# A change to a kernel

A Trainium2 kernel in Tile for eight cores. Each change is traced through the code before it is run; then its result is given, and at the end why.

## The inputs

From the reference program:

~~~python
D_MODEL = 1024
BATCH = 1
SEQ = 128
DEPTH = 2
DEC_BATCH = 1
DEC_SEQ = 512
PAST_LEN = 128
GRID_W = 64
MIX_W = D_MODEL
N_HEADS = 4
QK_DIM = 64
V_DIM = 2 * QK_DIM
ATTN_W = N_HEADS * V_DIM
F_GROUPS = 4
F_CH = (MIX_W - ATTN_W) // F_GROUPS
FOURIER_W = F_GROUPS * F_CH
QK_W = N_HEADS * 2 * QK_DIM
IN_W = 2 * QK_W + ATTN_W + FOURIER_W
ROPE_THETA = 10000.0
Q_BLOCK = 128
D_FF = 2816
N_EXPERTS = 8
TOP_K = 2
D_FF_E = 1024
N_DENSE = (DEPTH + 1) // 2
N_MOE = DEPTH // 2
N_MOD = 6
EPS = 1e-6
kernel_name = "hybrid_diffattn_fnet_prefix_dit_step"
_drawn_inputs = setup_float32
def setup_float32(seed: int = 0) -> dict:
    key = jax.random.key(0)
    ks = jax.random.split(key, 24)
    D = D_MODEL
    def nrm(k, shape, s):
        return jax.random.normal(k, shape, jnp.float32) * s
    return {
        "x_prompt": nrm(ks[0], (BATCH, SEQ, D), 1.0),
        "x_sample": nrm(ks[1], (DEC_BATCH, DEC_SEQ, D), 1.0),
        "cache_k": nrm(ks[2], (DEC_BATCH, DEPTH, PAST_LEN, N_HEADS, 2, QK_DIM), 1.0),
        "cache_v": nrm(ks[3], (DEC_BATCH, DEPTH, PAST_LEN, N_HEADS, V_DIM), 1.0),
        "c": nrm(ks[4], (DEC_BATCH, D), 1.0),
        "c_ctx": nrm(ks[5], (D,), 1.0),
        "g_attn_pre": 1.0 + nrm(ks[6], (DEPTH, D), 0.05),
        "g_attn_post": 1.0 + nrm(ks[7], (DEPTH, D), 0.05),
        "g_ffn_pre": 1.0 + nrm(ks[8], (DEPTH, D), 0.05),
        "g_ffn_post": 1.0 + nrm(ks[9], (DEPTH, D), 0.05),
        "w_ada": nrm(ks[10], (DEPTH, D, N_MOD * D), 0.5 * D ** -0.5),
        "b_ada": nrm(ks[11], (DEPTH, N_MOD * D), 0.01),
        "w_in": nrm(ks[12], (DEPTH, D, IN_W), D ** -0.5),
        "lam_params": nrm(ks[13], (DEPTH, 4, QK_DIM), 0.1),
        "g_subln": 1.0 + nrm(ks[14], (DEPTH, V_DIM), 0.05),
        "w_fnet": nrm(ks[15], (DEPTH, F_GROUPS, F_CH, F_CH), F_CH ** -0.5),
        "w_out": nrm(ks[16], (DEPTH, MIX_W, D), MIX_W ** -0.5),
        "w_gate": nrm(ks[17], (N_DENSE, D, D_FF), D ** -0.5),
        "w_up": nrm(ks[18], (N_DENSE, D, D_FF), D ** -0.5),
        "w_down": nrm(ks[19], (N_DENSE, D_FF, D), D_FF ** -0.5),
        "w_router": nrm(ks[20], (N_MOE, D, N_EXPERTS), D ** -0.5),
        "e_gate": nrm(ks[21], (N_MOE, N_EXPERTS, D, D_FF_E), D ** -0.5),
        "e_up": nrm(ks[22], (N_MOE, N_EXPERTS, D, D_FF_E), D ** -0.5),
        "e_down": nrm(ks[23], (N_MOE, N_EXPERTS, D_FF_E, D), D_FF_E ** -0.5),
    }
def setup_float32(seed=0):
    import zlib
    import numpy as np
    out = dict(_drawn_inputs(seed))
    spreads = {}
    factors = {}
    for name, (base, spread) in spreads.items():
        noise = np.random.default_rng([zlib.crc32(name.encode()), seed]).standard_normal(out[name].shape)
        drawn = base * np.exp(spread * noise) if base else spread * noise
        out[name] = __import__('jax').numpy.asarray(drawn.astype(out[name].dtype))
    for name, factor in factors.items():
        out[name] = (out[name] * factor).astype(out[name].dtype)
    return out
def setup_inputs():
    return {k: jnp.asarray(v).astype(jnp.bfloat16) for k, v in setup_float32(0).items()}
~~~

## The kernel

This version passes the check below. Parts that the changes do not touch are left out, as marked.

~~~python
import math
import numpy as np
import ml_dtypes
import concourse.tile as tile
import concourse.bass as bass
from concourse import mybir
from concourse.libnrt import CoreAddress, logical_to_physical_core_id
from concourse.replica_groups import get_dma_mask_from_physical
from concourse.kernels.custom_comms.mesh import tile_mesh_allgather_device, tile_mesh_alltoall_device
BF = mybir.dt.bfloat16
F32 = mybir.dt.float32
U32 = mybir.dt.uint32
I32 = mybir.dt.int32
AF = mybir.ActivationFunctionType
OP = mybir.AluOpType
AX = mybir.AxisListType
G8 = [list(range(8))]
EPS = 1e-6
CAP = 256
def input_shard_spec():
    ax = ("core_a", "core_b", "hbm")
    return {
        "w_gate": (None, None, ax),
        "w_up": (None, None, ax),
        "w_down": (None, ax, None),
        "e_gate": (None, ax, None, None),
        "e_up": (None, ax, None, None),
        "e_down": (None, ax, None, None),
    }
def _tables():
# ... lines 31 to 39 left out
    cols = np.tile(np.arange(64), 8)
    inv = 1.0 / (10000.0 ** (np.arange(0, 32, 2, dtype=np.float32) / 32))
    def tab(pos):
        ang = pos.astype(np.float32)[:, None] * inv[None, :]
        return np.concatenate([ang, ang], axis=-1)
# ... lines 45 to 48 left out
    R = np.zeros((128, 128))
    for b in range(4):
        for i in range(16):
            R[b * 32 + i, b * 32 + 16 + i] = -1
            R[b * 32 + 16 + i, b * 32 + i] = 1
    ident = np.eye(128)
    cst = np.concatenate([ident, R.T, np.full((128, 128), 1 / 1024), np.full((128, 128), 1 / 128)], 1)
    pc = np.zeros((8, 128, 2), np.float32)
    pc[1::2, :, 0] = 1.0
# ... lines 58 to 62 left out
    mt[:, 256:] = np.arange(CAP)
    f = lambda a: np.ascontiguousarray(a).astype(bf)
    return dict(ft=f(ft), fp=f(fp), fc=f(fc), cs=f(np.stack([cos, sin])), cst=f(cst), pc=pc, mt=f(mt),
                iota=np.tile(np.arange(8, dtype=np.float32), (128, 1)))
def kernel(tc, ins, outs):
    nc = tc.nc
    T = {k: nc.inline_tensor(v, name="tb_" + k) for k, v in _tables().items()}
    pid = nc.sync.partition_id()
    par = pid % 2
    hd = pid // 2
    with tc.sbuf_pool(name="w", bufs=1) as W, tc.sbuf_pool(name="s", bufs=1) as S, \
            tc.sbuf_pool(name="s2", bufs=2) as S2, tc.psum_pool(name="ps", bufs=1) as PS:
        nps = [0]
        def psb(dt=F32, i=None):
            if i is None:
                i = nps[0] % 4
                nps[0] += 1
            return PS.tile([128, 1024 if dt == F32 else 2048], dt, name=f"psb{i}", tag=f"psb{i}")
        dma = nc.sync.dma_start
        def gate(d, *after):
            for i in after:
                tc.add_manual_dep(d.ins, i.ins.name, mybir.DependencyInfo(mybir.DependencyClass.Sync, mybir.DependencyReason.DATA), reason="dma window")
        gates = []
        def gdma(**kw):
            d = nc.sync.dma_start(**kw)
            gate(d, *gates)
            return d
        tab = dict(load=None, users=[])
        def dep(a, b, cls):
            tc.add_manual_dep(a.ins, b.ins.name, mybir.DependencyInfo(cls, mybir.DependencyReason.DATA), reason="act table")
        def after(b, a):
            dep(b, a, mybir.DependencyClass.NoSync)
            return b
        def last_pool():
            return next(i for i in reversed(nc.cur_bb.bb.instructions) if i.engine == mybir.EngineType.Pool)
        def act_table(name):
            t = nc.scalar.preload_act_table_set(name)
            for u in tab["users"]:
                dep(t, u, mybir.DependencyClass.NoSync)
            tab["load"], tab["users"] = t, []
        def act(*a, **kw):
            i = nc.scalar.activation(*a, **kw)
            dep(i, tab["load"], mybir.DependencyClass.NoSync)
            tab["users"].append(i)
            return i
        adma = nc.scalar.dma_start
        crow = W.tile([16, 128], BF, name="crow")
        dma(out=crow[0:8, :], in_=ins["c_ctx"].rearrange("(k p) -> k p", p=128))
        dma(out=crow[8:16, :], in_=ins["c"][0].rearrange("(k p) -> k p", p=128))
        cst = W.tile([128, 512], BF, name="cst")
        cdma = adma(out=cst[:], in_=T["cst"][:, :])
        ident, RT, ones_d, ones_v = cst[:, 0:128], cst[:, 128:256], cst[:, 256:384], cst[:, 384:512]
        wA = W.tile([128, 8, 256], BF, name="wA", tag="wA")
        dma(out=wA[:], in_=ins["w_ada"][0][:, bass.ds(pid * 256, 256)].rearrange("(k p) f -> p k f", p=128))
        rowsA = W.tile([18, 128], BF, name="rowsA")
        adma(out=rowsA[0:16, :], in_=ins["g_attn_pre"].rearrange("l (k p) -> (l k) p", p=128))
        dma(out=rowsA[16:18, :], in_=ins["b_ada"][0, bass.ds(pid * 256, 256)].rearrange("(k p) -> k p", p=128))
        xall = S.tile([128, 5, 1024], BF, name="xall", tag="hn")
        dma(out=xall[:, 0, :], in_=ins["x_prompt"][0])
        for i in range(4):
            dma(out=xall[:, 1 + i, :], in_=ins["x_sample"][0, i * 128:(i + 1) * 128, :])
        rows = W.tile([60, 128], BF, name="rows")
        for j, n in enumerate(("g_attn_post", "g_ffn_pre", "g_ffn_post")):
# ... lines 126 to 131 left out
        def load_win(l, part=(0, 1)):
            if 0 in part:
                w_in.append(W.tile([128, 8, 384], BF, name=f"win{l}", tag=f"win{l}"))
            t = w_in[l]
            src = ins["w_in"][l]
            cols = ((0, 64, pid * 64), (64, 64, pid * 64 + 512), (128, 128, hd * 128 + 1024), (256, 128, hd * 128 + 1536))
            for i, (o, n, s) in enumerate(cols):
                if i // 2 in part:
                    gdma(out=t[:, :, o:o + n], in_=src[:, bass.ds(s, n)].rearrange("(k p) f -> p k f", p=128))
        kc = W.tile([128, 2, 64], BF, name="kc")
        vc = W.tile([128, 2, 128], BF, name="vc")
        cs = W.tile([128, 2, 512], BF, name="cs")
        pc = W.tile([128, 2], F32, name="pc")
        lpt = W.tile([128, 512], BF, name="lpt", tag="lpt")
        def loads_pro():
            load_win(0, (0,))
        def loads_pro2():
            load_win(0, (1,))
            gdma(out=cs[:], in_=T["cs"].rearrange("a p t -> p a t"))
            ckv = ins["cache_k"][0].rearrange("l t h m d -> t l (h m d)")
            cvv = ins["cache_v"][0].rearrange("l t h d -> t l (h d)")
            gdma(out=kc[:], in_=ckv[:, :, bass.ds(pid * 64, 64)])
            gdma(out=vc[:], in_=cvv[:, :, bass.ds(hd * 128, 128)])
            gdma(out=pc[:], in_=T["pc"][bass.ds(pid, 1)].rearrange("a p c -> (a p) c"))
            gdma(out=lpt[:], in_=ins["lam_params"].rearrange("l a d -> (l a d)").partition_broadcast(128))
        w_out = []
        def load_wout(l):
            t = W.tile([128, 8, 1024], BF, name=f"wout{l}", tag="wout")
            for h in (1, 0):
                gdma(out=t[:, 4 * h:4 * h + 4, :], in_=ins["w_out"][l, h * 512:(h + 1) * 512, :].rearrange("(k p) d -> p k d", p=128))
            w_out.append(t)
        def loads_mixer0():
            fT = W.tile([128, 4, 512], BF, name="fT", tag="fT")
            gdma(out=fT[:], in_=T["ft"][bass.ds(par, 1)].rearrange("a (k p) t -> p (a k) t", p=128))
            fP = W.tile([128, 128], BF, name="fP")
            gdma(out=fP[:], in_=T["fp"][bass.ds(par, 1)].rearrange("a p t -> (a p) t"))
            fC = W.tile([128, 128], BF, name="fC")
            gdma(out=fC[:], in_=T["fc"][bass.ds(par, 1)].rearrange("a p t -> (a p) t"))
            wfn = W.tile([128, 2, 128], BF, name="wfn")
            for l in range(2):
                gdma(out=wfn[:, l, :], in_=ins["w_fnet"][l, bass.ds(hd, 1)].rearrange("a p e -> (a p) e"))
            xo = W.tile([80, 1024], BF, name="xo")
            gdma(out=xo[0:16, :], in_=ins["x_prompt"][0, bass.ds(pid * 16, 16), :])
            gdma(out=xo[16:80, :], in_=ins["x_sample"][0, bass.ds(pid * 64, 64), :])
            wBC = W.tile([128, 10240], BF, name="wBC", tag="slA")
            wB = wBC[:, 0:4096].rearrange("p (k f) -> p k f", k=8)
            gdma(out=wB, in_=ins["w_ada"][0][:, bass.ds(pid * 512 + 2048, 512)].rearrange("(k p) f -> p k f", p=128))
            wC = wBC[:, 4096:10240].rearrange("p (k f) -> p k f", k=8)
            load_wout(0)
            wdn = W.tile([128, 8704], BF, name="wdn", tag="slB")
            wg = wdn[:, 0:2816].rearrange("p (k f) -> p k f", k=8)
            gdma(out=wg, in_=ins["w_gate"][0].rearrange("(k p) f -> p k f", p=128))
            wu = wdn[:, 2816:5632].rearrange("p (k f) -> p k f", k=8)
            gdma(out=wu, in_=ins["w_up"][0].rearrange("(k p) f -> p k f", p=128))
            wd = wdn[:, 5632:8704].rearrange("p (k f) -> p k f", k=3)
            return fT, fP, fC, wfn, xo, wB, wC, wg, wu, wd
        def loads_owner0():
            gdma(out=wd[:, 0:2, :], in_=ins["w_down"][0, 0:256, :].rearrange("(k p) d -> p k d", p=128))
            gdma(out=wd[0:96, 2, :], in_=ins["w_down"][0, 256:352, :])
            gdma(out=wC, in_=ins["w_ada"][1][:, bass.ds(pid * 768, 768)].rearrange("(k p) f -> p k f", p=128))
        def loads_ffn0():
            load_win(1)
            wr = W.tile([128, 8, 8], BF, name="wr")
            gdma(out=wr[:], in_=ins["w_router"][0].rearrange("(k p) e -> p k e", p=128))
            sel = W.tile([128, 256 + CAP], BF, name="sel")
            gdma(out=sel[:], in_=T["mt"][:, :])
            iota = W.tile([128, 8], F32, name="iota")
            gdma(out=iota[:], in_=T["iota"][:, :])
            return wr, sel, iota
        def loads_experts(n):
            t = W.tile([128, 8, 1024], BF, name=n, tag={"e_gate": "slA", "e_down": "slB", "e_up": "slC"}[n])
            for h in range(2):
                gdma(out=t[:, 4 * h:4 * h + 4, :], in_=ins[n][0, 0, h * 512:(h + 1) * 512, :].rearrange("(k p) f -> p k f", p=128))
            return t
        epsT = W.tile([128, 1], F32, name="epsT")
        nc.vector.memset(epsT[:], EPS)
        epsT2 = W.tile([128, 1], F32, name="epsT2")
        def warm(n, after, w=512, sync=True, i=None):
            p = psb(i=i)
            for j in range(n):
                m = nc.tensor.matmul(p[:, 0:w], ident, cst[:, 0:w], start=True, stop=True)
                if j == 0:
                    dep(m, after, mybir.DependencyClass.Sync if sync else mybir.DependencyClass.NoSync)
        pcr = psb(BF)
        nc.tensor.transpose(pcr[:, 0:16], crow[:], ident[0:16, 0:16])
        cT = W.tile([128, 2, 8], F32, name="cT")
        nc.vector.tensor_copy(cT[:].rearrange("p a b -> p (a b)"), pcr[:, 0:16])
        ce = W.tile([128, 16], F32, name="ce")
        nc.vector.tensor_scalar(ce[:], cT[:].rearrange("p a b -> p (a b)"), -80.0, None, op0=OP.max)
        act(ce[:], ce[:], AF.Exp, scale=-1.0)
        nc.vector.tensor_scalar(ce[:], ce[:], 1.0, None, op0=OP.add)
        nc.vector.reciprocal(ce[:], ce[:])
        sT = W.tile([128, 4, 8], BF, name="sT")
        warm(10, cdma)
        cv = cT[:].rearrange("p a b -> p (a b)")
        nc.vector.tensor_tensor(cv, cv, ce[:], op=OP.mult)
        nc.vector.tensor_copy(sT[:, 0:2, :].rearrange("p a b -> p (a b)"), cv)
        nc.vector.tensor_tensor(sT[:, 2:4, :].rearrange("p a b -> p (a b)"), cv, sT[:, 0:2, :].rearrange("p a b -> p (a b)"), op=OP.subtract)
        ss = W.tile([128, 5], F32, name="ss")
        junk = S.tile([128, 1024], BF, name="junk", tag="hT")
        rs0 = W.tile([128, 5], F32, name="rs0")
        junk2 = S.tile([128, 1024], BF, name="junk2", tag="e1")
        hS = W.tile([128, 8, 512], BF, name="hS", tag="hS")
        hP = W.tile([128, 8, 128], BF, name="hP")
        G1 = W.tile([128, 8, 2], F32, name="G1")
        def ss_x(i):
            if i % 2 == 0:
                return act(junk[:], xall[:, i, :], AF.Square, accum_out=ss[:, i:i + 1])
            else:
                return nc.vector.scalar_tensor_tensor(junk2[:], xall[:, i, :], 1.0, xall[:, i, :], op0=OP.mult, op1=OP.mult, accum_out=ss[:, i:i + 1])
        ss_x(0)
        s1_ = ss_x(1)
        prow = psb(BF)
        nc.tensor.transpose(prow[:, 0:18], rowsA[:], ident[0:18, 0:18])
        vecA = W.tile([128, 18], F32, name="vecA")
        after(nc.vector.tensor_copy(vecA[:], prow[:, 0:18]), s1_)
        vec = W.tile([128, 60], F32, name="vec")
        def vec_rest():
            p = psb(BF)
            nc.tensor.transpose(p[:, 0:60], rows[:], ident[0:60, 0:60])
            nc.vector.tensor_copy(vec[:], p[:, 0:60])
        def gvec(j, l):
            return vecA[:, 8 * l:8 * l + 8] if j == 0 else vec[:, 16 * j + 8 * l - 16:16 * j + 8 * l - 8]
        def mod_blocks(out, w, n, bias):
            return mod_add(out, mod_mm(w, n), n, bias)
        def mod_mm(w, n):
            p = psb(i=1)
            for i in range(n):
                for k in range(8):
                    nc.tensor.matmul(p[:, 4 * i:4 * i + 4], w[:, k, i * 128:(i + 1) * 128], sT[:, :, k], start=k == 0, stop=k == 7)
            return p
        def mod_add(out, p, n, bias):
            pi = p[:, 0:4 * n].rearrange("p (i c) -> p i c", c=4)
            nc.vector.tensor_tensor(out, pi[:, :, 0:2], bias.unsqueeze(2).broadcast_to([128, n, 2]), op=OP.add)
            return nc.vector.tensor_tensor(out, out, pi[:, :, 2:4], op=OP.add)
        mA = W.tile([128, 2, 2], F32, name="mA")
        gA = mod_blocks(mA[:], wA, 2, vecA[:, 16:18])
        mAr = W.tile([128, 8, 2, 2], F32, name="mAr")
        tile_mesh_allgather_device(tc, mAr[:], mA[:], "R p i c -> S p R i c", replica_groups=G8)
        mA16 = mAr[:].rearrange("p r i c -> p (r i) c")
        loads_pro()
        warm(8, gA)
        prb = W.tile([128, 1], F32, name="prb")
        gates[:] = [nc.gpsimd.tensor_copy(prb[:], mAr[:, 7, 1, 1:2])]
        loads_pro2()
        def rs_x(sl):
            act(rs0[:, sl], ss[:, sl], AF.Ln, bias=epsT[:], scale=1.0 / 1024)
            return act(rs0[:, sl], rs0[:, sl], AF.Exp, scale=-0.5)
        def mul_x(i):
            return nc.vector.tensor_scalar(xall[:, i, :], xall[:, i, :], rs0[:, i:i + 1], None, op0=OP.mult)
        ss_x(2)
        rs_x(slice(0, 2))
        s3_ = ss_x(3)
        after(mul_x(0), s3_)
        m1_ = mul_x(1)
        r23 = rs_x(slice(2, 4))
        g1_ = nc.vector.scalar_tensor_tensor(G1[:], mA16[:, 8:16, :], 1.0, gvec(0, 0).unsqueeze(2).broadcast_to([128, 8, 2]), op0=OP.add, op1=OP.mult)
        after(g1_, m1_)
        after(ss_x(4), r23)
        rs_x(slice(4, 5))
        for i in (2, 3, 4):
            after(mul_x(i), g1_)
        def put_h(o, pw, k, c, on_act):
            if on_act:
                act(o, pw, AF.Identity, scale=G1[:, k, c:c + 1], bias=mA16[:, k, c:c + 1])
            else:
                nc.vector.tensor_scalar(o, pw, G1[:, k, c:c + 1], mA16[:, k, c:c + 1], op0=OP.mult, op1=OP.add)
        for half in range(2):
            p = psb(BF, i=half)
            for k in range(4 * half, 4 * half + 4):
                nc.tensor.transpose(p[:, (k % 4) * 128:(k % 4) * 128 + 128], xall[:, 0, k * 128:(k + 1) * 128], ident)
            for k in range(4 * half, 4 * half + 4):
                put_h(hP[:, k, :], p[:, (k % 4) * 128:(k % 4) * 128 + 128], k, 0, half == 0)
        pq0 = psb(i=0)
        def pq0_mm(k):
            nc.tensor.matmul(pq0[:, 0:512], w_in[0][:, k, 0:128], hS[:, k, :], start=k == 0, stop=k == 7)
        for tag, ks, on_act, qs in ((2, (0, 1), 0, ()), (3, (2, 3), 1, ()), (1, (4, 5), 0, (0, 1)), (2, (6,), 0, (2,)), (3, (7,), 1, (4, 3, 5, 6, 7))):
            p = psb(BF, i=tag)
            for j in range(4):
                for k in ks:
                    nc.tensor.transpose(p[:, (k % 2) * 1024 + j * 128:(k % 2) * 1024 + j * 128 + 128], xall[:, 1 + j, k * 128:(k + 1) * 128], ident)
            for k in ks:
                put_h(hS[:, k, :], p[:, (k % 2) * 1024:(k % 2) * 1024 + 512], k, 1, on_act)
            for k in qs:
                pq0_mm(k)
        vec_rest()
        fT, fP, fC, wfn, xo, wB, wC, wg, wu, wd = loads_mixer0()
        EE = [None, None]
        def expand(name, m, j, g=None, plus1=False):
            v = m[:, 8 * j:8 * j + 8, :]
            E = W.tile([128, 8, 5], F32, name=name)
            if plus1:
                pr = W.tile([128, 8, 2], F32, name=name + "p")
                nc.gpsimd.tensor_scalar(pr[:], v, 1.0, None, op0=OP.add)
                v = pr[:]
            for (a, b), c in (((0, 1), 0), ((1, 5), 1)):
                vb = v[:, :, c:c + 1].broadcast_to([128, 8, b - a])
                if g is None:
                    nc.gpsimd.tensor_copy(E[:, :, a:b], vb)
                else:
                    nc.gpsimd.tensor_tensor(E[:, :, a:b], vb, g.unsqueeze(2).broadcast_to([128, 8, b - a]), op=OP.mult)
            return E
        def q4(v):
            return v.rearrange("p d (g q) -> p d g q", q=16)
        def b4(E, d0, d1):
            return E[:, d0:d1, :].unsqueeze(3).broadcast_to([128, d1 - d0, 5, 16])
        def ada_B():
            m = W.tile([128, 4, 2], F32, name="mB4")
            mod_blocks(m[:], wB, 4, vec[:, 50:54])
            mr = W.tile([128, 8, 4, 2], F32, name="mBr")
            tile_mesh_allgather_device(tc, mr[:], m[:], "R p i c -> S p R i c", replica_groups=G8)
            mB = mr[:].rearrange("p r i c -> p (r i) c")
            EE[0] = dict(ga=expand("ga0", mB, 0, gvec(1, 0)), g2=expand("g20", mB, 2, gvec(2, 0), True),
                         s2=expand("s20", mB, 1), gf=expand("gf0", mB, 3, gvec(3, 0)))
        def ada_C(p):
            m = W.tile([128, 6, 2], F32, name="mC6")
            mod_add(m[:], p, 6, vec[:, 54:60])
            mr = W.tile([128, 8, 6, 2], F32, name="mCr")
            tile_mesh_allgather_device(tc, mr[:], m[:], "R p i c -> S p R i c", replica_groups=G8)
            mC = mr[:].rearrange("p r i c -> p (r i) c")
            EE[1] = dict(g1=expand("g11", mC, 1, gvec(0, 1), True), s1=expand("s11", mC, 0),
                         ga=expand("ga1", mC, 2, gvec(1, 1)), g2=expand("g21", mC, 4, gvec(2, 1), True),
                         s2=expand("s21", mC, 3), gf=expand("gf1", mC, 5, gvec(3, 1)))
        lsc = W.tile([128, 2], F32, name="lsc")
        def lam_calc():
            lpv = lpt[:].rearrange("p (a b d) -> p a b d", b=2, d=64)
            lpp = W.tile([128, 4, 64], F32, name="lpp")
            nc.vector.tensor_tensor(lpp[:], lpv[:, :, 0, :], lpv[:, :, 1, :], op=OP.mult)
            lps = W.tile([128, 4], F32, name="lps")
            nc.vector.tensor_reduce(lps[:], lpp[:], axis=AX.X, op=OP.add)
            act(lps[:], lps[:], AF.Exp)
            for l in range(2):
                li = 0.8 - 0.6 * math.exp(-0.3 * l)
                nc.vector.tensor_tensor(lsc[:, l:l + 1], lps[:, 2 * l + 1:2 * l + 2], lps[:, 2 * l:2 * l + 1], op=OP.subtract)
                nc.vector.tensor_scalar(lsc[:, l:l + 1], lsc[:, l:l + 1], -1.0 - li, None, op0=OP.add)
                nc.vector.tensor_scalar(lsc[:, l:l + 1], lsc[:, l:l + 1], pc[:, 0:1], 1.0, op0=OP.mult, op1=OP.add)
        KT = [W.tile([64, 640], BF, name=f"KT{l}") for l in range(2)]
        MG = [W.tile([128, 128], BF, name=f"MG{l}") for l in range(2)]
        def kt_ctx(p):
            for l in range(2):
                nc.tensor.matmul(p[0:64, 128 * l:128 * l + 128], kc[:, l, :], ident)
                nc.vector.tensor_copy(KT[l][:, 512:640], p[0:64, 128 * l:128 * l + 128])
        def mg_calc(p):
            for l in range(2):
                nc.tensor.matmul(p[:, 256 + 128 * l:384 + 128 * l], fC[:], wfn[:, l, :])
                nc.scalar.copy(MG[l][:], p[:, 256 + 128 * l:384 + 128 * l])
        def v2(t):
            return t[:].rearrange("p (c d) t -> p c (d t)", c=2)
        def pv(p):
            return p[:].rearrange("p (c f) -> p c f", c=2)[:, :, 0:320]
        last_mm = [None]
        def rstd_of(sq, name, n=8, w=80, one=None):
            p = psb()
            for k in range(n):
                last_mm[0] = nc.tensor.matmul(p[:, 0:w], one if one is not None else ones_d, sq[:, k, :], start=k == 0, stop=k == n - 1)
            rl = S2.tile([128, w], F32, name="rl" + name, tag=f"rl{w}")
            rs = S2.tile([128, w], F32, name="rs" + name, tag=f"rs{w}")
            act(rl[:], p[:, 0:w], AF.Ln, bias=epsT[:])
            act(rs[:], rl[:], AF.Exp, scale=-0.5)
            return rs
        VP = ((nc.vector, 0, 6), (nc.gpsimd, 6, 8))
        def bro(rs, n):
            return rs[:].unsqueeze(1).broadcast_to([128, n, 80])
        def post_stats(pieces, GE):
            sq = S2.tile([128, 8, 80], BF, name="sq", tag="sq")
            t = S.tile([128, 8, 80], F32, name="pt", tag="pt")
            for p, d0, d1 in pieces:
                pw = p.rearrange("p (d t) -> p d t", t=80)
                act(sq[:, d0:d1, :], pw, AF.Square)
                nc.vector.tensor_tensor(q4(t[:, d0:d1, :]), q4(pw), b4(GE, d0, d1), op=OP.mult)
            return t, rstd_of(sq, "post")
        s0x = W.tile([128, 80], F32, name="s0x")
        XG = W.tile([128, 8, 80], F32, name="XG")
        def prep_stat(i=None, on_dve=True, sq_on_dve=False):
            sq = S2.tile([128, 8, 80], BF, name="sq", tag="sq")
            if sq_on_dve:
                nc.vector.tensor_tensor(sq[:], xT[:], xT[:], op=OP.mult)
            else:
                act(sq[:], xT[:], AF.Square)
            p = psb(i=i)
            for k in range(8):
                nc.tensor.matmul(p[:, 0:80], ones_d, sq[:, k, :], start=k == 0, stop=k == 7)
            if on_dve:
                nc.vector.tensor_copy(s0x[:], p[:, 0:80])
            else:
                nc.scalar.copy(s0x[:], p[:, 0:80])
        def prep_gain(GE, parts):
            for e, d0, d1 in parts:
                e.tensor_tensor(q4(XG[:, d0:d1, :]), q4(xT[:, d0:d1, :]), b4(GE, d0, d1), op=OP.mult)
        def norm_pair(pieces, GA, GE, SE, out, nwarm, i=None, lo=None, half=None, summed=None, fill=None):
            sq = S2.tile([128, 8, 80], BF, name="sq", tag="sq")
            sw = S.tile([128, 8, 80], BF, name="sw", tag="cat")
            su = S.tile([128, 8, 80], BF, name="su", tag="zT")
            t = S.tile([128, 8, 80], F32, name="pt", tag="pt")
            B = S.tile([128, 8, 80], F32, name="nB")
            st = psb(i=i)
            st2 = psb(i=None if i is None else i + 1)
            def stat(src, o, d0, d1, first, last):
                for k in range(d0, d1):
                    last_mm[0] = nc.tensor.matmul((st2 if o else st)[:, o:o + 80], ones_d, src[:, k, :], start=first and k == 0, stop=last and k == 7)
                    if summed and o == 0 and k == 0:
                        after(last_mm[0], summed)
            q = None
            for p, d0, d1 in pieces:
                pw = p.rearrange("p (d t) -> p d t", t=80)
                nc.vector.tensor_tensor(q4(t[:, d0:d1, :]), q4(pw), b4(GA, d0, d1), op=OP.mult)
                q = act(sq[:, d0:d1, :], pw, AF.Square)
                after(act(sw[:, d0:d1, :], t[:, d0:d1, :], AF.Square), q)
                stat(sq, 0, d0, d1, True, True)
            rl = S2.tile([128, 80], F32, name="rlp", tag="rl80")
            rs = S2.tile([128, 80], F32, name="rsp", tag="rs80")
            iq = S.tile([128, 80], F32, name="iq")
            act(rl[:], st[:, 0:80], AF.Ln, bias=epsT[:])
            act(rs[:], rl[:], AF.Exp, scale=-0.5)
            act(iq[:], rl[:], AF.Exp, scale=-1.0)
            for e, d0, d1 in VP:
                e.tensor_tensor(su[:, d0:d1, :], xT[:, d0:d1, :], t[:, d0:d1, :], op=OP.mult)
                bi = e.tensor_tensor(q4(B[:, d0:d1, :]), q4(t[:, d0:d1, :]), b4(GE, d0, d1), op=OP.mult)
                if e is nc.vector:
                    bv = bi
            stat(su, 160, 0, 8, True, False)
            stat(sw, 80, 0, 8, False, True)
            if fill:
                fill()
            warm(nwarm, last_mm[0], w=256, sync=False)
            v = S.tile([128, 80], F32, name="nv")
            v2_ = S.tile([128, 80], F32, name="nv2")
            after(nc.vector.scalar_tensor_tensor(v[:], st2[:, 160:240], 2.0, rs[:], op0=OP.mult, op1=OP.mult), bv)
            nc.vector.tensor_tensor(v2_[:], st2[:, 80:160], iq[:], op=OP.mult)
            nc.vector.tensor_tensor(v[:], v[:], s0x[:], op=OP.add)
            nc.vector.tensor_tensor(v[:], v[:], v2_[:], op=OP.add)
            vi = nc.vector.tensor_scalar(v[:], v[:], 0.0, None, op0=OP.max)
            rl2 = S2.tile([128, 80], F32, name="rlq", tag="rl80")
            rs2 = S2.tile([128, 80], F32, name="rsq", tag="rs80")
            act(rl2[:], v[:], AF.Ln, bias=epsT[:])
            act(rs2[:], rl2[:], AF.Exp, scale=-0.5)
            prev = {nc.vector: vi, nc.gpsimd: None}
            parts = ((nc.vector, 0, 3), (nc.gpsimd, 3, 4), (nc.vector, 4, 8)) if half else ((nc.vector, 0, 3), (nc.gpsimd, 3, 4), (nc.vector, 4, 7), (nc.gpsimd, 7, 8))
            for e, d0, d1 in parts:
                b = B[:, d0:d1, :]
                j = e.tensor_tensor(b, b, bro(rs, d1 - d0), op=OP.mult)
                if prev[e]:
                    after(j, prev[e])
                e.tensor_tensor(b, b, XG[:, d0:d1, :], op=OP.add)
                e.tensor_tensor(b, b, bro(rs2, d1 - d0), op=OP.mult)
                prev[e] = e.tensor_tensor(q4(out[:, d0:d1, :]), q4(b), b4(SE, d0, d1), op=OP.add)
                if d0 == 3 and half:
                    half(0)
            if half:
                half(1)
            if lo is not None:
                for e, d0, d1 in ((nc.vector, 0, 5), (nc.gpsimd, 5, 8)):
                    b = B[:, d0:d1, :]
                    j = e.tensor_tensor(q4(b), q4(b), b4(SE, d0, d1), op=OP.add)
                    after(j, prev[e])
                    prev[e] = e.tensor_tensor(lo[:, d0:d1, :], b, out[:, d0:d1, :], op=OP.subtract)
            def update(last=None):
                j = nc.vector.tensor_tensor(t[:], t[:], bro(rs, 8), op=OP.mult)
                after(j, last or prev[nc.vector])
                nc.vector.tensor_tensor(xT[:], xT[:], t[:], op=OP.add)
            return update
        def mixer(l, early, late, ha=None):
            w = w_in[l]
            vf = S.tile([128, 5, 256], BF, name="vf")
            kv = S.tile([128, 192], BF, name="kv", tag=f"kv{l}")
            e1 = S.tile([128, 8, 2, 80], BF, name="e1", tag="e1")
            qk = S.tile([128, 512], BF, name="qk")
            qp = S.tile([64, 128], BF, name="qp")
            kp = S.tile([64, 128], BF, name="kp")
            t1 = S.tile([128, 512], BF, name="t1")
            t2 = S.tile([128, 512], BF, name="t2")
            QT = S.tile([64, 512], BF, name="QT")
            zT = S.tile([128, 640], BF, name="zT", tag="zT")
            pT = S.tile([128, 5, 512], BF, name="pT", tag="hT")
            pTp = S.tile([128, 128], BF, name="pTp")
            b3 = psb(i=3)
            def vf_tile(i, p):
                for k in range(8):
                    if i == 0:
                        nc.tensor.matmul(p, hP[:, k, :], w[:, k, 64:384], start=k == 0, stop=k == 7)
                    else:
                        nc.tensor.matmul(p, hS[:, k, (i - 1) * 128:i * 128], w[:, k, 128:384], start=k == 0, stop=k == 7)
                if i == 0:
                    nc.scalar.copy(vf[:, 0, :], p[:, 64:320])
                    nc.scalar.copy(kv[:], p[:, 0:192])
                else:
                    nc.scalar.copy(vf[:, i, :], p)
            if ha is None:
                rS = lambda k: hS[:, k, :]
                rP = lambda k: hP[:, k, :]
                oS_ = lambda p: p[:, 0:512]
                oP_ = lambda p: p[:, 512:640]
            else:
                rS = lambda k: ha[:, k // 4, :, k % 4, 16:80]
                rP = lambda k: ha[:, k // 4, :, k % 4, 0:16]
                oS_ = lambda p: p[:, 0:512].rearrange("p (r t) -> p r t", r=8)
                oP_ = lambda p: p[:, 512:640].rearrange("p (r t) -> p r t", r=8)
            pq = psb(i=0) if l else pq0
            for k in range(8 if l else 0):
                nc.tensor.matmul(oS_(pq), w[:, k, 0:128], rS(k), start=k == 0, stop=k == 7)
# ... lines 532 to 548 left out
            def scores(i, p):
                if i == 0:
                    nc.tensor.matmul(p[:, 0:128], qp[:], kp[:])
                else:
                    q = QT[:, (i - 1) * 128:i * 128]
                    nc.tensor.matmul(p[:, 0:512], q, KT[l][:, 0:512])
                    nc.tensor.matmul(p[:, 512:640], q, KT[l][:, 512:640])
                return p
            ix = {}
            def softmax(i, p):
                n = 128 if i == 0 else 640
                st = S2.tile([128, 4], F32, name="st", tag="st")
                ix[i, "mx"] = nc.vector.tensor_reduce(st[:, 0:1], p[:, 0:n], axis=AX.X, op=OP.max, negate=True)
                pe = S2.tile([128, 640], BF, name="pe", tag="pe")
                ix[i, "ex"] = act(pe[:, 0:n], p[:, 0:n], AF.Exp, bias=st[:, 0:1], accum_out=st[:, 1:2])
                nc.vector.reciprocal(st[:, 2:3], st[:, 1:2])
                dg = S2.tile([128, 128], BF, name="dg", tag="dg")
                ix[i, "dg"] = nc.vector.tensor_scalar(dg[:], ident, st[:, 2:3], lsc[:, l:l + 1], op0=OP.mult, op1=OP.mult)
                return pe, dg
            def transp(i, pe, dg, pt, split=False):
                nk = 1 if i == 0 else 5
                for k in range(nk):
# ... lines 571 to 583 left out
            def pvm(i):
                sl = slice((i - 1) * 128, i * 128)
                for k in range(5):
                    vv = vf[:, 1 + k, 0:128] if k < 4 else vc[:, l, :]
                    last_mm[0] = nc.tensor.matmul(b3[:, sl], vv, pT[:, k, sl], start=k == 0, stop=k == 4)
# ... lines 589 to 633 left out
            r1 = S.tile([128, 8, 2, 80], BF, name="r1")
# ... lines 635 to 637 left out
            oS = S.tile([128, 4, 80], F32, name="oS")
            cat = S.tile([128, 8, 80], BF, name="cat", tag="cat")
            oi = nc.vector.tensor_tensor(oS[:], rv[:, :, 0, 0, :], rv[:, :, 1, 0, :], op=OP.add)
            nc.vector.tensor_tensor(cat[:, 4:8, :], rv[:, :, 0, 1, :], rv[:, :, 1, 1, :], op=OP.add)
            sqo = S.tile([128, 1, 320], BF, name="sqo")
# ... lines 643 to 645 left out
            gs = W.tile([128, 1], F32, name=f"gs{l}")
# ... lines 647 to 658 left out
        def caches(l, kv):
            kvr = S.tile([128, 8, 192], BF, name="kvr")
            tile_mesh_allgather_device(tc, kvr[:], kv[:], "R p f -> S p R f", replica_groups=G8)
            dma(out=outs[2][0, l].rearrange("t h m d -> t (h m) d"), in_=kvr[:, :, 0:64])
            dma(out=outs[3][0, l], in_=kvr[:].rearrange("p (h m) c -> p h m c", m=2)[:, :, 0, 64:192])
        def ffn(hall, wgt, wut, wdt, tiles, gate=None, mid=None):
            n = len(tiles)
            hT = S.tile([128, 8, 2, 320], BF, name="hT", tag="hT")
            for grp in (tiles[0:2], tiles[2:]):
# ... lines 668 to 677 left out
                for (o, m), (pg, pu) in zip(grp, acc):
                    f = tiles.index((o, m))
                    sg = S2.tile([128, 2, 320], BF, name="sg", tag="sg")
# ... lines 681 to 683 left out
            yt = S.tile([128, 5120], BF, name="y", tag="hn")
# ... lines 685 to 704 left out
        PC = ((0, 5), (5, 8))
        def ypieces(yt):
            return [yt[:, 640 * a:640 * b].rearrange("p (r d t) -> p r d t", r=8, t=80) for a, b in PC]
        class Scatter:
            def __init__(self):
                for h, (d0, d1) in enumerate(PC):
                    rrs[h] = S.tile([128, 8, d1 - d0, 80], BF, name=f"rr{h}", tag=f"rr{h}")
                self.outs = [rrs[h][:].rearrange("p s d t -> p s (d t)") for h in range(2)]
                self.cm = tc.collective(replica_groups=G8, shared_outs=self.outs, sems=2, stream="rs")
                self.cc = self.cm.__enter__()
            def send(self, y, h):
                inc = self.cc.remote_dma_broadcast_einops(self.outs[h], y[h].rearrange("p s d t -> p s (d t)"),
                                                          remote_sem=self.cc.sems[h], rearrange="R P S F -> S P R F")
                self.cc.wait_inc(self.cc.sems[h], inc, acquire=[self.outs[h]])
            def close(self):
                self.cm.__exit__(None, None, None)
        sum_mm = [None]
        def rs_sum(after, nw=6):
            if nw:
                warm(nw, after)
            out = []
            for c, (a, b) in enumerate(PC):
                pp = psb()
                for s in range(8):
                    sum_mm[0] = nc.tensor.matmul(pp[:, 0:80 * (b - a)], ident, rrs[c][:, s, :, :].rearrange("p d t -> p (d t)"), start=s == 0, stop=s == 7)
                out.append((pp[:, 0:80 * (b - a)], a, b))
            return out
        def allgather(h):
            ha = S.tile([128, 2, 8, 4, 80], BF, name="ha", tag="hn")
            def half(j):
                tile_mesh_allgather_device(tc, ha[:, j], h[:, 4 * j:4 * j + 4, :], "R p d t -> S p R d t", replica_groups=G8, stream=f"ag{j}")
            return ha, half
        xT = W.tile([128, 8, 80], F32, name="xT")
        def late0(e1last):
            p = psb(BF, i=2)
            for k in range(8):
                nc.tensor.transpose(p[:, k * 80:(k + 1) * 80], xo[:, k * 128:(k + 1) * 128], ident[0:80, 0:80])
            after(nc.vector.tensor_copy(xT[:].rearrange("p d t -> p (d t)"), p[:, 0:640]), e1last)
            prep_gain(EE[0]["g2"], ((nc.gpsimd, 0, 8),))
            prep_stat(3, False)
        kv0, oi, pp = mixer(0, ada_B, late0)
        h2 = S2.tile([128, 8, 80], BF, name="h2", tag="h2")
        ha, half = allgather(h2)
        gates[:] = [oi]
        loads_owner0()
        pC = []
        norm_pair(pp, EE[0]["ga"], EE[0]["g2"], EE[0]["s2"], h2, 28, 2, half=half, fill=lambda: pC.append(mod_mm(wC, 6)))()
        ada_C(pC[0])
        act_table("silu_and_others")
        hm = nc.vector.tensor_copy(epsT2[:], ha[:, 1, 7, 3, 79:80])
        gates[:] = [hm]
        wr, sel, iota = loads_ffn0()
        eu = loads_experts("e_up")
        def mid1():
            prep_stat(sq_on_dve=True)
            prep_gain(EE[1]["g1"], VP)
        pp = ffn(ha, wg, wu, wd, [(0, 128), (128, 128), (256, 96)], mid=mid1)
        h2 = S2.tile([128, 8, 80], BF, name="h2", tag="h2")
        ha, half = allgather(h2)
        norm_pair(pp, EE[0]["gf"], EE[1]["g1"], EE[1]["s1"], h2, 40, half=half, summed=sum_mm[0])()
        with tc.issue_after(last_pool()):
            caches(0, kv0)
        prep_gain(EE[1]["g2"], ((nc.gpsimd, 0, 8),))
        for j in range(2):
            nc.scalar.copy(hP[:, 4 * j:4 * j + 4].rearrange("p d (r t) -> p r d t", r=8), ha[:, j, :, :, 0:16])
# ... lines 770 to 774 left out
        eg = loads_experts("e_gate")
        kv1, oi, pp = mixer(1, lambda: prep_stat(1, False), lambda e: None, ha)
        gates[:] = [oi]
        ed = loads_experts("e_down")
        h2 = S2.tile([128, 8, 80], BF, name="h2", tag="h2")
        h2lo = W.tile([128, 8, 80], BF, name="h2lo", tag="h2lo")
        x_update = norm_pair(pp, EE[1]["ga"], EE[1]["g2"], EE[1]["s2"], h2, 16, 2, h2lo)
        hnTM = [W.tile([128, 5, 512], BF, name=f"hnTM{j}", tag=f"win{j}") for j in range(2)]
        hnt = [W.tile([80, 512], BF, name=f"hnt{j}", tag=("lpt", "fo")[j]) for j in range(2)]
        pl = psb(i=2)
        def send_tokens(j):
            tile_mesh_allgather_device(tc, hnTM[j][:], hnt[j].rearrange_multi_partition("(j p) d -> j p d", p=16), "R j p d -> S (R p) j d", replica_groups=G8, stream=f"ag{j}")
        for j in range(2):
            ptm = psb(BF, i=j)
            for k in range(4):
                tk = nc.tensor.transpose(ptm[0:80, k * 128:(k + 1) * 128], h2[:, 4 * j + k, :], ident)
            hc = nc.scalar.copy(hnt[j][:], ptm[0:80, 0:512])
            send_tokens(j)
# ... lines 793 to 796 left out
        lg = W.tile([80, 8], F32, name="lg")
        mx = W.tile([80, 8], F32, name="mx")
        nc.vector.max(mx[:], pl[0:80, 0:8])
        gw = W.tile([80, 4], F32, name="gw")
# ... lines 801 to 804 left out
        mi = W.tile([80, 8], U32, name="mi")
        nc.vector.max_index(mi[:], mx[:], lg[:])
        mf = W.tile([80, 8], F32, name="mf")
        nc.vector.tensor_copy(mf[:], mi[:])
        ga = W.tile([80, 8], F32, name="ga")
        gb = W.tile([80, 8], F32, name="gb")
        gt = W.tile([80, 8], F32, name="gt")
# ... lines 812 to 817 left out
        warm(14, hk, w=256, sync=False)
        gr = W.tile([128, 5], F32, name="gr")
        tile_mesh_alltoall_device(tc, gr[:], gt.rearrange_multi_partition("(j p) e -> j p e", p=16), "R j p S -> S (R p) j", replica_groups=G8, stream="gates")
        tri, one1, iot = sel[:, 0:128], sel[:, 128:256], sel[:, 256:256 + CAP]
        mk = W.tile([128, 5], F32, name="mk")
        nc.vector.tensor_scalar(mk[:], gr[:], 0.0, None, op0=OP.is_gt)
        mkb = W.tile([128, 5], BF, name="mkb")
        nc.vector.tensor_copy(mkb[:], mk[:])
        cm = W.tile([128, 6], BF, name="cm")
        nc.vector.memset(cm[:, 0:1], 0.0)
        nc.vector.tensor_tensor_scan(cm[:, 1:6], mk[:], mk[:], 0.0, op0=OP.add, op1=OP.bypass)
        pp = psb()
        nc.tensor.matmul(pp[:, 0:6], one1, cm[:], start=True, stop=False)
        pk = nc.tensor.matmul(pp[:, 0:5], tri, mkb[:], start=False, stop=True)
        warm(10, pk, w=256, sync=False)
        pos = W.tile([128, 6], F32, name="pos")
        nc.vector.tensor_copy(pos[:], pp[:, 0:6])
        cnt = W.tile([1, 1], I32, name="cnt")
        pos_i = nc.vector.tensor_copy(cnt[:], pos[0:1, 5:6])
        xs = W.tile([128, 13, CAP], BF, name="xs", tag="hS")
        xg, Sm = xs[:, 0:8], xs[:, 8:13]
        Sg = W.tile([128, 5, CAP], BF, name="Sg", tag="fT")
        hE = S.tile([128, 8, CAP], BF, name="hE", tag="hT")
        yE = W.tile([128, CAP // 128, 1024], BF, name="yE", tag="wA")
        ST = S.tile([128, CAP // 128, 640], BF, name="ST", tag="e1")
        yt = S.tile([128, 5120], BF, name="y", tag="hn")
        y = ypieces(yt)
        xhl = [W.tile([128, 8, 80], BF, name=f"xhl{n}", tag=("xhi", "h2lo")[n]) for n in range(2)]
        def expert_block(s0, ns):
            nst = ns // 128
            if s0:
                ps = S2.tile([128, 5], F32, name="ps", tag="ps")
# ... lines 850 to 875 left out
            for f in range(8):
# ... lines 877 to 880 left out
                sg = S2.tile([128, CAP], BF, name="sgE", tag="sg")
# ... lines 882 to 926 left out
        xTM = W.tile([80, 1024], F32, name="xTM", tag="wA")
# ... lines 928 to 934 left out
        t = S.tile([128, 8, 80], BF, name="tb", tag="cat")
        sq = S2.tile([128, 8, 80], BF, name="sq", tag="sq")
# ... lines 937 to 945 left out
        rs = W.tile([80, 2], F32, name="rsf")
# ... lines 947 to 953 left out
        fo = [W.tile([80, 512], BF, name=f"fo{j}", tag=("lpt", "fo")[j]) for j in range(2)]
# ... lines 955 to 977 left out
~~~

## The check

Each version is built for the chip and then run in the instruction-level simulator with its race detector on. The run must end, and the outputs must be finite and agree with the reference within bounds. A version can fail by a data race, a semaphore race, a deadlock, NaN or inf, wrong values, a read of memory that it has not written, or a refusal by the build. The simulator fills memory that was never written with NaN and refuses most reads of bytes that still belong to an earlier tile. Tile gives a tile its slot at its first write; tiles of one tag take their slots in the order in which the code first writes them, while other ready work may be reordered; a deadlock over slots is found when the kernel is built. The race detector takes semaphore waits and drains, with what follows from them, as order. Queue order serves between TensorE's matmuls and transposes, except in the row-tile case below; on another engine it does not order a compute instruction's write after an earlier compute instruction's read, whatever the distance. It also counts as data races, when nothing orders them, two engines on one PSUM bank and 32-partition quadrant, reads included; two matmuls from different row tiles of one tiling mode into one bank and quadrant; and two Pool instructions in which different Q7 cores both read or both write the same 16 partitions, the cores being counted from each operand's start partition. A wait on an engine's compute instruction covers its earlier compute instructions. Most reads of SBUF or PSUM bytes last written under another tensor's name are refused, padding included.

## Change 1, to the kernel above

~~~diff
--- before.py
+++ after.py
@@ -83,6 +83,7 @@
             for i in after:
                 tc.add_manual_dep(d.ins, i.ins.name, mybir.DependencyInfo(mybir.DependencyClass.Sync, mybir.DependencyReason.DATA), reason="dma window")
         gates = []
+        last_mm = [None]
         def gdma(**kw):
             d = nc.sync.dma_start(**kw)
             gate(d, *gates)
@@ -186,9 +187,9 @@
             wd = wdn[:, 5632:8704].rearrange("p (k f) -> p k f", k=3)
             return fT, fP, fC, wfn, xo, wB, wC, wg, wu, wd
         def loads_owner0():
+            gdma(out=wC, in_=ins["w_ada"][1][:, bass.ds(pid * 768, 768)].rearrange("(k p) f -> p k f", p=128))
             gdma(out=wd[:, 0:2, :], in_=ins["w_down"][0, 0:256, :].rearrange("(k p) d -> p k d", p=128))
             gdma(out=wd[0:96, 2, :], in_=ins["w_down"][0, 256:352, :])
-            gdma(out=wC, in_=ins["w_ada"][1][:, bass.ds(pid * 768, 768)].rearrange("(k p) f -> p k f", p=128))
         def loads_ffn0():
             load_win(1)
             wr = W.tile([128, 8, 8], BF, name="wr")
@@ -209,7 +210,7 @@
         def warm(n, after, w=512, sync=True, i=None):
             p = psb(i=i)
             for j in range(n):
-                m = nc.tensor.matmul(p[:, 0:w], ident, cst[:, 0:w], start=True, stop=True)
+                m = last_mm[0] = nc.tensor.matmul(p[:, 0:w], ident, cst[:, 0:w], start=True, stop=True)
                 if j == 0:
                     dep(m, after, mybir.DependencyClass.Sync if sync else mybir.DependencyClass.NoSync)
         pcr = psb(BF)
@@ -253,17 +254,20 @@
         def gvec(j, l):
             return vecA[:, 8 * l:8 * l + 8] if j == 0 else vec[:, 16 * j + 8 * l - 16:16 * j + 8 * l - 8]
         def mod_blocks(out, w, n, bias):
-            return mod_add(out, mod_mm(w, n), n, bias)
+            return mod_add(out, mod_mm(w, n)[0], n, bias)[1]
         def mod_mm(w, n):
             p = psb(i=1)
+            first = None
             for i in range(n):
                 for k in range(8):
-                    nc.tensor.matmul(p[:, 4 * i:4 * i + 4], w[:, k, i * 128:(i + 1) * 128], sT[:, :, k], start=k == 0, stop=k == 7)
-            return p
+                    m = nc.tensor.matmul(p[:, 4 * i:4 * i + 4], w[:, k, i * 128:(i + 1) * 128], sT[:, :, k], start=k == 0, stop=k == 7)
+                    first = first or m
+            last_mm[0] = m
+            return p, first
         def mod_add(out, p, n, bias):
             pi = p[:, 0:4 * n].rearrange("p (i c) -> p i c", c=4)
-            nc.vector.tensor_tensor(out, pi[:, :, 0:2], bias.unsqueeze(2).broadcast_to([128, n, 2]), op=OP.add)
-            return nc.vector.tensor_tensor(out, out, pi[:, :, 2:4], op=OP.add)
+            j = nc.vector.tensor_tensor(out, pi[:, :, 0:2], bias.unsqueeze(2).broadcast_to([128, n, 2]), op=OP.add)
+            return j, nc.vector.tensor_tensor(out, out, pi[:, :, 2:4], op=OP.add)
         mA = W.tile([128, 2, 2], F32, name="mA")
         gA = mod_blocks(mA[:], wA, 2, vecA[:, 16:18])
         mAr = W.tile([128, 8, 2, 2], F32, name="mAr")
@@ -343,9 +347,9 @@
             mB = mr[:].rearrange("p r i c -> p (r i) c")
             EE[0] = dict(ga=expand("ga0", mB, 0, gvec(1, 0)), g2=expand("g20", mB, 2, gvec(2, 0), True),
                          s2=expand("s20", mB, 1), gf=expand("gf0", mB, 3, gvec(3, 0)))
-        def ada_C(p):
+        def ada_C(p, prior):
             m = W.tile([128, 6, 2], F32, name="mC6")
-            mod_add(m[:], p, 6, vec[:, 54:60])
+            after(mod_add(m[:], p, 6, vec[:, 54:60])[0], prior)
             mr = W.tile([128, 8, 6, 2], F32, name="mCr")
             tile_mesh_allgather_device(tc, mr[:], m[:], "R p i c -> S p R i c", replica_groups=G8)
             mC = mr[:].rearrange("p r i c -> p (r i) c")
@@ -379,7 +383,6 @@
             return t[:].rearrange("p (c d) t -> p c (d t)", c=2)
         def pv(p):
             return p[:].rearrange("p (c f) -> p c f", c=2)[:, :, 0:320]
-        last_mm = [None]
         def rstd_of(sq, name, n=8, w=80, one=None):
             p = psb()
             for k in range(n):
@@ -451,9 +454,11 @@
                     bv = bi
             stat(su, 160, 0, 8, True, False)
             stat(sw, 80, 0, 8, False, True)
+            wi = 0 if i == 2 else None
             if fill:
-                fill()
-            warm(nwarm, last_mm[0], w=256, sync=False)
+                warm(5, last_mm[0], w=256, sync=False, i=wi)
+                after(fill()[1], last_mm[0])
+            warm(nwarm, last_mm[0], w=256, sync=False, i=wi)
             v = S.tile([128, 80], F32, name="nv")
             v2_ = S.tile([128, 80], F32, name="nv2")
             after(nc.vector.scalar_tensor_tensor(v[:], st2[:, 160:240], 2.0, rs[:], op0=OP.mult, op1=OP.mult), bv)
@@ -488,7 +493,7 @@
             def update(last=None):
                 j = nc.vector.tensor_tensor(t[:], t[:], bro(rs, 8), op=OP.mult)
                 after(j, last or prev[nc.vector])
-                nc.vector.tensor_tensor(xT[:], xT[:], t[:], op=OP.add)
+                return nc.vector.tensor_tensor(xT[:], xT[:], t[:], op=OP.add)
             return update
         def mixer(l, early, late, ha=None):
             w = w_in[l]
@@ -748,8 +753,11 @@
         gates[:] = [oi]
         loads_owner0()
         pC = []
-        norm_pair(pp, EE[0]["ga"], EE[0]["g2"], EE[0]["s2"], h2, 28, 2, half=half, fill=lambda: pC.append(mod_mm(wC, 6)))()
-        ada_C(pC[0])
+        def fill():
+            pC.append(mod_mm(wC, 6))
+            return pC[0]
+        up = norm_pair(pp, EE[0]["ga"], EE[0]["g2"], EE[0]["s2"], h2, 28, 2, half=half, fill=fill)()
+        ada_C(pC[0][0], up)
         act_table("silu_and_others")
         hm = nc.vector.tensor_copy(epsT2[:], ha[:, 1, 7, 3, 79:80])
         gates[:] = [hm]
~~~

### Trace

1. The diff, hunk by hunk:
 - `last_mm = [None]` moves from before `rstd_of` to beside `gates`. It is a Python list and holds no memory.
 - `loads_owner0` issues the `wC` load (tag slA, columns 4096:10240 of `wBC`) before the two `wd` loads (tag slB).
 - `warm` also stores its last matmul in `last_mm[0]`.
 - `mod_mm` (tag psb1) keeps its first matmul, stores its last one in `last_mm[0]`, and returns `(p, first)`. `mod_blocks` and `mod_add` are adapted to pairs.
 - `ada_C(p, prior)` adds a NoSync edge from `prior` to the first add.
 - `norm_pair` sets `wi = 0 if i == 2 else None`, adds a `warm(5, ...)` before the fill, adds `after(fill()[1], last_mm[0])`, and gives the warms tag psb0.
 - `update` returns its last add.
 - The call site gets a named `fill`, and `up` is passed to `ada_C`.

2. Is `last_mm` defined before each use? `warm` is first called after `cdma`, and the list is now made next to `gates`, above it. `rstd_of` and `pvm` still close over the same name in `kernel`. No second definition remains, because the old line is removed. Closed by the line `last_mm = [None]` under `gates = []`.

3. Does the new load order write bytes too early? `wC` is `wBC[:, 4096:10240]` and `wB` is columns 0:4096, so the two are disjoint parts of one tile. Both views are defined in `loads_mixer0`, before `loads_owner0` runs. The `wd` loads write columns 5632:8704 of `wdn`. All three carry `gate(d, *gates)` on `oi`. `wC` is read by `mod_mm(wC, 6)` after its load in code order. 6 blocks × 128 = 768 columns, which matches `pid * 768`. The swap touches no shared byte.

4. Do the pair returns fit their users? `mod_blocks` calls `mod_add(out, mod_mm(w, n)[0], n, bias)[1]`, so it passes the PSUM tile and gives back the second add, as `gA` needs for `warm(8, gA)`. `ada_B` ignores the result. `ada_C` takes `pC[0][0]`, the tile, and applies `after` to element `[0]`, the first add. `first = first or m` keeps the matmul of i=0, k=0, as long as an instruction object is truthy. The types fit.

5. Does the `ada_C` edge close a loop? `prior` is `up`, the add on `xT` at the end of `update`, a VectorE instruction. It depends on `t`, `rs` and the previous VectorE work of `norm_pair`. None of these reads `EE[1]` or `mC6`; this call uses `EE[0]` throughout. So the edge runs forward in code order, from `update` to the later `mod_add`. This edge is acyclic.

6. What do the PSUM tags hold in the first `norm_pair`, with i=2? `st = psb(i=2)` and `st2 = psb(i=3)`. Both warms take psb0 and the fill takes psb1. The pieces in `pp` come out of the mixer, where the allocating lines are left out. Their readers are `tensor_tensor(q4(t...), q4(pw), ...)` and `act(sq..., pw, AF.Square)`, which come before `stat(su, ...)`. `update` reads `t`, not `pw`. A piece sitting in psb0 or psb1 can therefore be released before the warm or the fill needs its slot, with no dependence on either.

7. The warms with `i=0` no longer advance `nps`. Later `psb()` calls shift by one after the first `norm_pair`, and by two after the third. In the second `norm_pair` the sequence is two pieces from `rs_sum`, `st`, `st2`, then the warm: five consecutive numbers modulo 4, so the warm reuses the first piece's tag whatever the start. The banks inside `ffn` and `expert_block` are in left-out lines, and nothing about them is assumed here. From the printed lines no new circular wait follows from the shift.

8. Now the new edge: `after(fill()[1], last_mm[0])`. What does `last_mm[0]` name when it is read? The line before, `warm(5, last_mm[0], w=256, sync=False, i=wi)`, leaves `last_mm[0]` at the fifth warm matmul. Python evaluates call arguments from left to right. `fill()[1]` is evaluated first and runs `mod_mm(wC, 6)`.

9. By hand inside that call: i=0, k=0 makes a matmul on `p[:, 0:4]`, and `first` becomes it. i=0, k=1 leaves `first` alone. A middle trip, i=3, k=0, writes `p[:, 12:16]`. The last trip, i=5, k=7, writes `p[:, 20:24]` with stop, and `m` is this 48th matmul. Then `last_mm[0] = m` runs, and `return p, first` hands back matmul 1.

10. Only then is the second argument, `last_mm[0]`, evaluated. It is matmul 48, not the fifth warm. `after(b, a)` executes `dep(b, a, NoSync)`, which is `tc.add_manual_dep(a.ins, b.ins.name, ...)` as `dep` passes it its own first two arguments: `dep(a=first, b=matmul 48)`. Which direction is that? In `warm`, `dep(m, after, ...)` makes the warm follow `after`, and in `act`, `dep(i, tab["load"], ...)` makes the activation follow its table load. So the first name waits for the second, and matmul 1 must come after matmul 48.

11. Is there an order the other way, from matmul 1 to matmul 48? Both write one PSUM tile, psb1. Columns 0:24 of F32 are 96 bytes, so all six groups lie in the first 2 KiB bank of the tile. Both are on TensorE, so the pair keeps queue order: the dependency tracking works by bank and holds two TensorE instructions on one bank of this tile in program order. The Trainium skill's PSUM page gives the reason such an order matters: a first matmul of a group clears `has_written` over the whole bank, so groups opened inside one another lose partial sums. Matmul 48 therefore stands behind matmul 47, and so on back to matmul 1.

12. The two together make a cycle: matmul 1 waits for matmul 48, and matmul 48 stands behind matmul 1. The edge being NoSync does not help, since it still constrains the scheduler's order. Neither instruction can become ready. `mod_add` then never gets `p`, so `EE[1]` and everything that needs it cannot be placed. This depends on no timing and no core number; it happens while the schedule is formed.

13. The remaining call sites: the second and third `norm_pair` calls pass no `fill`, so the branch is skipped. The new `warm(5)` itself reads `ident` and `cst`, both loaded long before, and writes only psb0.

14. Weighing: steps 2 to 7 leave no fault in the printed lines. Step 12 is certain on every schedule, provided same-bank TensorE writes carry program order, and it comes at build time before any value is computed. Without that order, group 0 would merely run late, which leaves a small chance of passing. The forecast is a deadlock found by the build, on the self-referring edge of the fill matmuls.

Verdict before the run: it deadlocks (chance of passing: 6 in 100).

### Result

The version deadlocked.

~~~text
concourse.bass_interp.DeadlockException: Deadlock detected!
Core 0, ins I-794, InstMatmult from kernel.py::263 deadlocked waiting for instruction I-841, InstMatmult from kernel.py::263 to start in instruction I-794
Core 0, ins I-795, InstMatmult from kernel.py::263 deadlocked waiting for instruction I-794, InstMatmult from kernel.py::263 to start in instruction I-795
Core 0, ins I-803, InstMatmult from kernel.py::263 deadlocked waiting for instruction I-801, InstMatmult from kernels/tile_own_8
~~~

## Trying a fix

Steps 8 to 12 found this fault. I-794 is the fill's matmul 1 and I-841 matmul 48, both from line 263; I-795 waits behind I-794. The I-803 line is cut off. The fifth warm matmul must be saved before `fill()` rewrites `last_mm[0]`.

~~~diff
--- before.py
+++ after.py
@@ -458,5 +458,6 @@
             if fill:
                 warm(5, last_mm[0], w=256, sync=False, i=wi)
-                after(fill()[1], last_mm[0])
+                prior = last_mm[0]
+                after(fill()[1], prior)
             warm(nwarm, last_mm[0], w=256, sync=False, i=wi)
             v = S.tile([128, 80], F32, name="nv")
~~~

Matmul 1 of the fill now waits for the fifth warm, which reads only `ident` and `cst`, so the edge runs forward. The following warms still queue behind matmul 48. No memory or semaphore is added. The remaining risk is a fault hidden by the deadlock: left-out lines that read `last_mm[0]` after a `warm` or `mod_mm`, or a mixer piece still holding psb0 or psb1. The printed readers release such a piece first, so a pass is likely. Chance of passing: 90 in 100.

The patched version passed the check.

The run confirms that the build finds an order and that the checked outputs agree; the patched version was not run on a chip. The patch cures the fault for the check: the fill's first matmul now follows the fifth warm, as the change intended. It gives up no part of the change. The moved `wC` load, the psb0 warms and the `ada_C` edge passed together and were not tested alone.

## Why change 1 failed

The rule comes from the code: arguments are evaluated left to right, and `after(b, a)` makes `b` follow `a`. Where the edge is meant for the value from before `fill()`, a name that `fill()` rewrites must therefore be read before the call. Before the change, `mod_mm` left `last_mm` alone and `fill()` stood under no added edge, so the order of matmuls within one bank met nothing that ran against it.

On a chip. The build stops while the instructions are being ordered, so no program exists and nothing reaches a chip.

The trace in hindsight. Steps 8 to 10 decided it, and they hold. Steps 11 and 12 relied on the tracker keeping same-bank TensorE writes in order. The wait between neighbouring matmuls in the message supports this inside one group, though the printed message does not show every link.

The waiter in the first line also settles the doubt in step 4 about `first = first or m`: the first matmul is kept. Steps 6 and 7 rested partly on left-out lines of `mixer` and `ffn`; the patched version passed the check with the same tags.

To carry over. When a change passes a mutable "last instruction" name as an argument beside a call that issues instructions, check whether that call rewrites the name before it is read, and follow the resulting dependency edge in its direction.
